# A change to a kernel

A Trainium2 kernel in raw Bass. Each change is traced through the code before it is run; then its result is given, and at the end why.

## The inputs

From the reference program:

~~~python
D_MODEL = 1024
BATCH = 1
SEQ = 256
DEPTH = 2
CHUNK = 64
LOOKBACK_CHUNKS = 8
BAND = (LOOKBACK_CHUNKS + 1) * CHUNK
N_MIXERS = 2
N_HEADS = 16
HEAD_DIM = D_MODEL // N_HEADS
MAX_REL = 128
N_REL = 2 * MAX_REL + 1
SSM_GROUP = 16
SSM_GROUPS = D_MODEL // SSM_GROUP
SSM_STATE = 64
DT_MIN = 1e-3
DT_MAX = 1e-1
N_EXPERT_GROUPS = 4
EXPERTS_PER_GROUP = 8
N_EXPERTS = N_EXPERT_GROUPS * EXPERTS_PER_GROUP
TOP_K = 2
D_EXPERT = D_MODEL // 4
RMS_EPS = 1e-6
NEG_BIG = -1e30
kernel_name = "interleaved_chunkattn_s5_hiermoe"
_drawn_inputs = setup_inputs
def setup_inputs(seed: int = 0) -> dict:
    key = jax.random.key(seed)
    ks = jax.random.split(key, 24)
    n_attn = (DEPTH + 1) // 2
    n_ssm = DEPTH // 2
    D, F = D_MODEL, D_EXPERT
    nrm = jax.random.normal
    f32 = jnp.float32
    log_step = jax.random.uniform(ks[5], (n_ssm, SSM_GROUPS), f32,
                                  float(np.log(DT_MIN)), float(np.log(DT_MAX)))
    lam_im_base = jnp.pi * jnp.arange(SSM_STATE, dtype=f32)
    return {
        "x": nrm(ks[0], (BATCH, SEQ, D), f32),
        "norm_mix": 1.0 + 0.02 * nrm(ks[1], (DEPTH, D), f32),
        "norm_ffn": 1.0 + 0.02 * nrm(ks[2], (DEPTH, D), f32),
        "norm_final": 1.0 + 0.02 * nrm(ks[3], (D,), f32),
        "attn_w_qkv": nrm(ks[4], (n_attn, D, 3 * D), f32) * D ** -0.5,
        "attn_w_o": nrm(ks[6], (n_attn, D, D), f32) * D ** -0.5,
        "attn_rel_bias": 0.1 * nrm(ks[7], (n_attn, N_HEADS, N_REL), f32),
        "ssm_lambda_re": -0.5 + 0.01 * nrm(ks[8], (n_ssm, SSM_GROUPS, SSM_STATE), f32),
        "ssm_lambda_im": lam_im_base + 0.01 * nrm(ks[9], (n_ssm, SSM_GROUPS, SSM_STATE), f32),
        "ssm_log_step": log_step,
        "ssm_b_re": nrm(ks[10], (n_ssm, SSM_GROUPS, SSM_STATE, SSM_GROUP), f32) * (2 * SSM_GROUP) ** -0.5,
        "ssm_b_im": nrm(ks[11], (n_ssm, SSM_GROUPS, SSM_STATE, SSM_GROUP), f32) * (2 * SSM_GROUP) ** -0.5,
        "ssm_c_re": nrm(ks[12], (n_ssm, SSM_GROUPS, SSM_GROUP, SSM_STATE), f32) * SSM_STATE ** -0.5,
        "ssm_c_im": nrm(ks[13], (n_ssm, SSM_GROUPS, SSM_GROUP, SSM_STATE), f32) * SSM_STATE ** -0.5,
        "ssm_d": nrm(ks[14], (n_ssm, D), f32),
        "ssm_w_out": nrm(ks[15], (n_ssm, D, 2 * D), f32) * D ** -0.5,
        "moe_w_group_router": nrm(ks[16], (DEPTH, D, N_EXPERT_GROUPS), f32) * D ** -0.5,
        "moe_b_group_router": 0.01 * nrm(ks[17], (DEPTH, N_EXPERT_GROUPS), f32),
        "moe_w_expert_router": nrm(ks[18], (DEPTH, N_EXPERT_GROUPS, D, EXPERTS_PER_GROUP), f32) * D ** -0.5,
        "moe_b_expert_router": 0.01 * nrm(ks[19], (DEPTH, N_EXPERT_GROUPS, EXPERTS_PER_GROUP), f32),
        "moe_w_gate": nrm(ks[20], (DEPTH, N_EXPERTS, D, F), f32) * D ** -0.5,
        "moe_w_up": nrm(ks[21], (DEPTH, N_EXPERTS, D, F), f32) * D ** -0.5,
        "moe_w_down": nrm(ks[22], (DEPTH, N_EXPERTS, F, D), f32) * F ** -0.5,
    }
def setup_inputs(seed=0):
    import zlib
    import numpy as np
    out = dict(_drawn_inputs(seed))
    spreads = {}
    factors = {}
    for name, (base, spread) in spreads.items():
        noise = np.random.default_rng([zlib.crc32(name.encode()), seed]).standard_normal(out[name].shape)
        drawn = base * np.exp(spread * noise) if base else spread * noise
        out[name] = __import__('jax').numpy.asarray(drawn.astype(out[name].dtype))
    for name, factor in factors.items():
        out[name] = (out[name] * factor).astype(out[name].dtype)
    return out
~~~

## The kernel

This version passes the check below. Parts that the changes do not touch are left out, as marked.

~~~python
from contextlib import ExitStack
import numpy as np
import concourse.bass as bass
from concourse import mybir
F32 = mybir.dt.float32
I32 = mybir.dt.int32
ALU = mybir.AluOpType
ACT = mybir.ActivationFunctionType
AX = mybir.AxisListType
P = 128
D = 1024
T = 256
TT = T // P
KT = D // P
H, HD = 16, 64
# ... lines 16 to 19 left out
G, GC, NS = 64, 16, 64
# ... lines 21 to 23 left out
BLK = 4
# ... lines 25 to 28 left out
E = EG * EPG
F = D // 4
FT = F // P
CAP = 32
WINDOWS = T // CAP
ROUND = P // CAP
OCT = 2 * ROUND
QS = OCT * CAP
NO = E // OCT
TAKES = OCT * 2 + ROUND
BLOCK_TURN = 3
# ... lines 40 to 43 left out
RING = 4
SLOT = 3 * D * F // P
REV = 2 * T - 1 - P
WCOL = D // RING
HPS = WCOL // P
UNITS = 6
MAT = D * F // P
GU = 2 * MAT
# ... lines 52 to 61 left out
def trunk_program(nc, a, out):
    ctx = ExitStack()
    with ctx:
        base = (nc.sbuf_base + 63) // 64 * 64
        where = [base]
        def fixed(name, shape, dt=F32):
            n = int(np.prod(shape[1:])) * 4
            t = nc.alloc_sbuf_tensor_at(name, shape, dt, offset=where[0])
            where[0] += (n + 63) // 64 * 64
            return t
        def sem(name):
            return ctx.enter_context(nc.semaphore(name))
        extra_at = where[0]
        extra = fixed("extra", [P, MAT + MAT // 2])
        ring = fixed("ring", [P, RING, SLOT])
        x = fixed("x", [P, TT, D])
        normw_at = where[0]
        normw = fixed("normw", [P, D])
        xnT_at = where[0]
        xnT = fixed("xnT", [P, KT, T])
        q4_at = where[0]
        q4 = fixed("q4", [P, 4 * T])
        par = fixed("par", [P, 5, ST])
        router_w = fixed("router_w", [P, 2, KT, NR])
        router_b = fixed("router_b", [P, 2, NR])
        normw_k = fixed("normw_k", [P, 2, KT])
        ident_pad = fixed("ident_pad", [P, LEAD + P])
        ident = ident_pad[:, LEAD:]
        before = fixed("before", [P, P])
        ones = fixed("ones", [P, P])
        slot_iota = fixed("slot_iota", [P, CAP])
        rev_e = fixed("rev_e", [P, E])
        rev_g = fixed("rev_g", [P, EG])
        small = fixed("small", [P, 12, TT])
        lam_at = where[0]
        lam = fixed("lam", [ST, 2, P])
        logstep = fixed("logstep", [ST, 2])
        rank = fixed("rank", [P, TT, E])
        gates = fixed("gates", [P, TT, E])
        route_at = where[0]
        route = fixed("route", [P, 6, TT, E])
        glog = fixed("glog", [P, TT, NR])
        gexp = fixed("gexp", [P, TT, EG])
        sel = fixed("sel", [P, TT, E])
        count_i = fixed("count_i", [P, 4], I32)
        hot = fixed("hot", [P, E])
        pick_o = fixed("pick_o", [P, TT, ROUND, CAP])
        gq_o = fixed("gq_o", [P, TT])
        gslot_o = fixed("gslot_o", [P, 1])
        sc = fixed("sc", [P, 6, ST])
        arena = where[0]
        def at(name, shape, off, dt=F32):
            return nc.alloc_sbuf_tensor_at(name, shape, dt, offset=arena + 4 * off)
        qk = at("qk", [P, 2, 4, T], 0)
        v = at("v", [P, 2, TT, WCOL], 2048)
        oT = at("oT", [P, KT, T], 3072)
        bias = at("bias", [P, H, 3 * P], 5120)
        s_sb = at("s_sb", [P, 2, 2, 3 * P], 11264)
# ... lines 120 to 133 left out
        pick = at("pick", [P, TT, OCT, CAP], 6144)
# ... lines 135 to 137 left out
        sg = at("sg", [P, 2, F], 7168)
        hid = at("hid", [P, 2, F], 7680)
        hidT = at("hidT", [P, 2, FT, P], 8192)
        gq = at("gq", [P, TT, OCT], 8704)
        gslot = at("gslot", [P, 2], 8720)
        disc = at("disc", [ST, 12, P], 17952)
        ahead_gu = [at("ahead_gu0", [P, GU], 13856), at("ahead_gu1", [P, GU], 8736)]
        ahead_gu_next = at("ahead_gu_next", [P, GU], 14880)
        sixth = over("sixth", [P, MAT], xnT_at)
        first_gate = at("first_gate", [P, MAT], 4096)
        ahead_d = [at("ahead_d0", [P, MAT], 11808), at("ahead_d1", [P, MAT], 8736 + GU)]
# ... lines 149 to 171 left out
        uT = at("uT", [P, GJ, P], 4096)
        s_in = at("s_in", [P, JP, 2, 2, NS], 2048)
        z = at("z", [P, 2, 2, 512], 2048)
        squared = [at("squared0", [P, TT, 512], 6144), at("squared1", [P, TT, 512], 4096)]
# ... lines 176 to 182 stand in the diff
        wb_dram = nc.dram_tensor("chunk_inputs", (P, 3, 2048), F32).ap()
        x_loaded, small_loaded = sem("x_loaded"), sem("small_loaded")
        raw_loaded = sem("raw_loaded")
        ahead_full = sem("ahead_full")
        rb_loaded, rev_ready, rev_stored, bias_loaded = (sem(n) for n in ("rb_loaded", "rev_ready", "rev_stored", "bias_loaded"))
        normw0_loaded, normw_loaded = sem("normw0_loaded"), sem("normw_loaded")
        const_ready, pool_chain = sem("const_ready"), sem("pool_chain")
        dve_chain = sem("dve_chain")
# ... lines 191 to 196 stand in the diff
        disc_ready, disc_curves, inv_ready = sem("disc_ready"), sem("disc_curves"), sem("inv_ready")
        const_turned, const_evac = sem("const_turned"), sem("const_evac")
        wb_stored, wb_loaded = sem("wb_stored"), sem("wb_loaded")
        maps_loaded, regrouped = sem("maps_loaded"), sem("regrouped")
# ... lines 201 to 210 left out
        rs_ready, rows_ready = sem("rs_ready"), sem("rows_ready")
# ... lines 212 to 216 left out
        class MoeSems:
            def __init__(self, tag):
# ... lines 219 to 225 left out
                self.gu_done = sem(f"gu_done_{tag}")
# ... lines 227 to 237 left out
        main = MoeSems("main")
        spill = MoeSems("spill")
        more = [MoeSems(f"more{i}") for i in range(2)]
        for i in range(2):
            more[i].window = sem(f"window_{i}")
            more[i].ring_passed = sem(f"ring_passed_{i}")
            more[i].full = sem(f"more_full{i}")
            more[i].x0 = 4
        class Pass:
            def __init__(self, S, n, rounds=2, tiles=ROUND, layer=None, octet=None, buf=0):
                self.S, self.n, self.rounds, self.tiles, self.layer = S, n, rounds, tiles, layer
                self.octet, self.spill = octet, tiles == 1
                self.k = rounds * n
                self.units = 1 if self.spill else 4
                self.rows = P
# ... lines 253 to 256 left out
                self.gslots = 1 if self.spill else ROUND
                self.table = None if self.spill else (None, 1, 2, 3)[octet or 0]
            def closes(self, r):
                return self.octet == NO - 1 and r == 1
            def downs(self, r):
                return self.k + r + 1 + (self.layer if self.octet is not None else 0)
        def layer_passes(layer):
            octs = [Pass(main, NO * layer + j, layer=layer, octet=j, buf=j % 2) for j in range(NO)]
            return octs[:2] + [Pass(spill, layer, rounds=1, tiles=1, layer=layer)] + octs[2:]
        def gate_early(p):
            return p.layer == 1 and p.octet == 0
# ... lines 268 to 278 stand in the diff
        out_rows = out[0].rearrange("(k r u) d -> u r k d", r=BLK, u=TT)
        block = ctx.enter_context(nc.Block())
        class Chain:
            def __init__(self, eng, s, start=0):
# ... lines 283 to 288 left out
        def _(sp):
# ... lines 290 to 293 left out
            def load_qkv(s):
                for i in range(3):
                    sp.dma_start(ring[:, s, :].rearrange("p (i k n) -> p i k n", i=3, k=KT)[:, i],
                                 wqkv[:, :, i * D + s * WCOL:i * D + (s + 1) * WCOL]).then_inc(slot_full[s], 16)
            def load_first():
                dst = ring[:, 0, :].rearrange("p (i k n) -> p i k n", i=3, k=KT)
                sp.dma_start(dst[:, 0], wqkv[:, :, 0:WCOL]).then_inc(second_full[0], 16)
                sp.dma_start(dst[:, 1], wqkv[:, :, D:D + WCOL]).then_inc(down_full[0], 16)
                for ks in (slice(0, 3), slice(3, 6), slice(6, KT)):
                    sp.dma_start(dst[:, 2, ks], wqkv[:, ks, 2 * D:2 * D + WCOL]).then_inc(slot_full[0], 16)
            load_first()
            sp.wait_ge(rev_stored, 16)
            def lo(heads):
                return bass.AP(tensor=rev_dram.tensor, offset=T - P + REV * heads.start,
                               ap=[[1, P], [REV, heads.stop - heads.start], [1, P]])
            def hi(heads):
                return bass.AP(tensor=rev_dram.tensor, offset=REV * heads.start,
                               ap=[[1, P], [REV, heads.stop - heads.start], [1, 2 * P]])
            def load_bias(heads, full):
                for cols, src in ((slice(0, P), lo), (slice(P, 3 * P), hi)):
                    sp.dma_start(bias[:, heads, cols], src(heads)).then_inc(full, 16)
# ... lines 315 to 339 left out
            wg = a["moe_w_gate"].rearrange("l e (p c) f -> p (l e) (c f)", p=P)
            wu = a["moe_w_up"].rearrange("l e (p c) f -> p (l e) (c f)", p=P)
            wd = a["moe_w_down"].rearrange("l e (p j) d -> p (l e) (j d)", p=P)
            def gate_up(layer, e, s, half, full, rows=slice(0, MAT)):
                src = (wg, wu)[half][:, bass.ds(E * layer + e, 1), rows].rearrange("p o n -> p (o n)")
                sp.dma_start(ring[:, s, half * MAT + rows.start:half * MAT + rows.stop], src).then_inc(full, 16)
            def down(layer, e, s, full):
                src = wd[:, bass.ds(E * layer + e, 1), :].rearrange("p o n -> p (o n)")
                sp.dma_start(ring[:, s, GU:SLOT], src).then_inc(full, 16)
            def experts(layer):
                S, k0 = main, 2 * NO * layer
                first = OCT * group_of(0)
                for s in range(RING):
# ... lines 353 to 359 stand in the diff
                def expert_at(turn, s):
                    e = OCT * group_of(turn // 2) + ROUND * (turn % 2) + s
# ... lines 362 to 388 stand in the diff
                        sp.wait_ge(main.gath_done, 4 * NO)
                        sp.dma_start(normw_b[:], norms[2].rearrange("(b o c) -> b o c", b=BLK, o=1).to_broadcast([BLK, 32, 2 * P]))\
                          .then_inc(small_loaded, 16)
                    if turn == 2 * NO - 2:
                        for half, full in enumerate((down_full, None)):
                            for _, s in downs:
                                cols = slice(512 * half, 512 * (half + 1))
                                src = wd[:, bass.ds(E * layer + expert[2 * NO - 1, s], 1), :].rearrange("p o (j d) -> p (o j) d", j=FT)
                                sp.dma_start(ring[:, s, GU:SLOT].rearrange("p (j d) -> p j d", j=FT)[:, :, cols], src[:, :, cols])\
                                  .then_inc(full[s] if full else x_loaded, 16)
                        return
                    for at in downs[held:]:
                        down(layer, expert[at], at[1], down_full[at[1]])
                    if held:
# ... lines 403 to 414 stand in the diff
                e = E * layer + OCT * group_of(0) + ROUND + 1 + layer
                sp.dma_start(extra[:, 0:MAT], wg[:, e, :]).then_inc(ahead_full, 16)
                sp.dma_start(extra[:, MAT:], wu[:, e, 0:MAT // 2]).then_inc(ahead_full, 16)
            def load_ahead(layer):
                e = E * layer + OCT * group_of(0) + ROUND
                for half, w in enumerate((wg, wu)):
                    sp.dma_start(ahead_gu[layer][:, half * MAT:(half + 1) * MAT], w[:, e, :]).then_inc(ahead_full, 16)
                sp.dma_start(ahead_d[layer][:], wd[:, e, :]).then_inc(ahead_full, 16)
                if layer:
                    for half, w in enumerate((wg, wu)):
                        sp.dma_start(ahead_gu_next[:, half * MAT:(half + 1) * MAT], w[:, e + 1, :]).then_inc(ahead_full, 16)
            def other_windows(layer):
                most = sp.value_load(count_i[0:1, layer:layer + 1], min_val=0, max_val=T)
                R = more[layer]
                with sp.If(most > CAP):
                    sp.wait_ge(main.down_done, (2 * NO + 1) * (layer + 1))
                    with sp.Fori(0, WINDOWS - 1) as w:
                        with sp.Fori(0, NO) as it:
                            for r in range(2):
                                sp.wait_ge(R.ring_passed, 2 * NO * w + 2 * it + r + 1)
                                for s in range(RING):
                                    for half in range(2):
                                        gate_up(layer, OCT * it + ROUND * r + s, s, half, R.full)
                                    down(layer, OCT * it + ROUND * r + s, s, R.full)
                    sp.wait_ge(R.down_done, 2 * NO * (WINDOWS - 1))
# ... lines 440 to 452 left out
            def load_regrouped():
                sp.wait_ge(ms_ready, 1)
                sp.wait_ge(tr_done, 4)
                rows = a["x"][0].rearrange("(k r u) d -> r k u d", r=BLK, u=TT)
                for r in range(BLK):
                    sp.dma_start(x[NK * r:NK * (r + 1)], rows[r]).then_inc(x_loaded, 16)
            load_extra(0)
            load_regrouped()
            for s in range(RING):
# ... lines 462 to 464 left out
                sp.dma_start(ring[:, s, 0:KT * WCOL].rearrange("p (k n) -> p k n", k=KT),
                             wo[:, :, s * WCOL:(s + 1) * WCOL]).then_inc(slot_full[s], 16)
                down(0, OCT * group_of(0) + s, s, down_full[s])
                gate_up(0, OCT * group_of(0) + s, s, 1, second_full[s])
# ... lines 469 to 473 left out
            sp.wait_ge(main.gu_done, 2 * NO)
            sp.wait_ge(wb_stored, 48)
            sp.dma_start(ring[:, 2, 0:4096], wb_dram[:, 0:2, :].rearrange("p i n -> p (i n)")).then_inc(wb_loaded, 16)
            sp.dma_start(ring[:, 3, 0:2048], wb_dram[:, 2, :]).then_inc(wb_loaded, 16)
            def load_wout(s):
                dst = ring[:, s, 0:KT * 2 * WCOL].rearrange("p (k h n) -> p k h n", k=KT, h=2)
                for h in range(2):
                    sp.dma_start(dst[:, :, h, :], wout[:, :, h * D + s * WCOL:h * D + (s + 1) * WCOL])\
                      .then_inc(slot_full[s], 16)
# ... lines 483 to 486 left out
            load_wout(2)
            load_wout(3)
            sp.wait_ge(y_done, 2)
            for s in range(RING):
# ... lines 491 to 496 stand in the diff
            sp.wait_ge(rows_ready, 7)
            for r in range(BLK):
                sp.dma_start(out_rows[0, r], xn[NK * r:NK * (r + 1), 0, :]).then_inc(out_stored, 16)
            sp.wait_ge(out_stored, 16 * TT * BLK)
        @block.gpsimd
        def _(pool):
            pc = Chain(pool, pool_chain)
            def load_normw(i):
                pool.wait_ge(xn_ready, 2 * i)
                pool.dma_start(normw[:], norms[i].rearrange("(o d) -> o d", o=1).to_broadcast([P, D]))\
                    .then_inc(normw_loaded, 16)
            G_ = nc.gpsimd
            def weigh_rows(layer):
                dst, last = (xn, xw)[layer], 2 * RING * (layer + 1)
                def weighed(tt, q):
                    return G_.tensor_tensor(dst[:, tt, :].rearrange("p (c q) -> p q c", c=KT)[:, q],
                                            x[:, tt, :].rearrange("p (q c) -> p q c", c=KT)[:, q],
                                            normw[:].rearrange("p (q c) -> p q c", c=KT)[:, q], ALU.mult)
# ... lines 515 to 517 left out
                weighed(1, slice(0, late))
                pool.wait_ge(mix_added, last - 1)
                weighed(0, slice(0, P)).then_inc(rows_ready, 1)
                pool.wait_ge(mix_added, last)
                weighed(1, slice(late, P)).then_inc(rows_ready, 1)
# ... lines 523 to 601 left out
            def chunk_outputs(pairs):
                pool.wait_ge(const_evac, 2)
                for i in pairs:
                    if i == 1:
                        pool.wait_ge(main.down_done, 2)
                    if i == 2:
                        pool.wait_ge(main.gu_done, 2)
# ... lines 609 to 661 left out
            def tables(sizes):
                co, si = (t[:].rearrange("p j b k -> p (j b) k") for t in (cosT, sinT))
                if sizes[0] == 1:
                    pool.wait_ge(main.gu_done, 2)
# ... lines 666 to 682 left out
            nc.gpsimd.memset(ones[:], 1.0).then_inc(const_ready, 1)
# ... lines 684 to 703 left out
            pool.wait_ge(main.first_done, 2)
# ... lines 705 to 720 left out
            pool.wait_ge(rows_ready, 3)
            for l in (5, 3, 1):
                G_.memset(toe(l, slice(0, GC * (Q - 1 - l))), 0.0)
            pool.wait_ge(xn_ready, 2 * 2 + 1)
            G_.memset(xk[:, :, :, :, 0:1], 0.0).then_inc(tables_ready, 1)
# ... lines 726 to 731 stand in the diff
            G_.tensor_tensor(xh[:], x[:, :, 0:512], normw[:, 0:512].unsqueeze(1).to_broadcast([P, TT, 512]), ALU.mult)\
              .then_inc(rows_ready, 1)
        @block.scalar
        def _(act):
            act.dma_start(rb_row[:], a["attn_rel_bias"][0]).then_inc(rb_loaded, 16)
            act.wait_ge(const_ready, 1)
            nc.scalar.activation(gq_o[:, 0:1], ones[:, 0:1], ACT.Copy)
            act.dma_start(normw_0[:], norms[0].rearrange("(p k) -> p k", p=P)).then_inc(normw0_loaded, 16)
            def square_rows():
                act.wait_ge(main.x_added, 4 * (2 * NO - 1) + 2)
                for tt in range(TT):
                    nc.scalar.activation(xn[:, tt, 512:D], x[:, tt, 0:512], ACT.Square, accum_out=small[:, 7, tt:tt + 1])
                act.wait_ge(main.x_added, 4 * (2 * NO - 1) + 3)
                nc.scalar.activation(xn[:, 0, 0:512], x[:, 0, 512:D], ACT.Square, accum_out=small[:, 0, 0:1]).then_inc(rms_ready, 1)
            def last_rows():
                act.wait_ge(rs_ready, 3)
                act.wait_ge(rows_ready, 6)
                for tt in range(TT):
                    nc.scalar.activation(xn[:, tt, 0:512], xh[:, tt, :], ACT.Copy, scale=small[:, 6, tt:tt + 1]).then_inc(rows_ready, 1)
                act.wait_ge(rows_ready, 8)
# ... lines 752 to 754 left out
            def chunk_squares(half):
                for tt in range(TT):
                    ins = nc.scalar.activation(squared[half][:, tt, :], x[:, tt, 512 * half:512 * (half + 1)], ACT.Square,
                                               accum_out=small[:, (7, 0)[half], tt:tt + 1])
                if half:
                    ins.then_inc(rms_ready, 1)
            def norm_root(i):
                act.wait_ge(ms_ready, i + 1)
                nc.scalar.activation(small[:, 2, :], small[:, 1, :], ACT.Sqrt).then_inc(rms_ready, 1)
# ... lines 764 to 786 left out
            def evac_o(hp):
                act.wait_ge(o_done, hp + 1)
                rows = ps[:, 7, 0:T].rearrange("p (t q) -> p t q", t=TT)[:, :, ::-1].rearrange("p t (k r u) -> p u r t k", r=BLK, u=TT)
# ... lines 790 to 822 left out
            def take_first(p):
                for u in range(4):
                    r, half = divmod(u, 2)
# ... lines 826 to 839 left out
            def moe_act(p, after):
                S = p.S
                slots = CAP if p.spill else P
                for r in range(p.rounds):
# ... lines 844 to 851 left out
                    if not p.spill:
                        act.wait_ge(S.gu_done, p.k + r + 1)
                        nc.scalar.activation(sg[:, r, :], ps[:, GUB, 0:F], ACT.Silu).then_inc(S.silu_done, 1)
                    early = r == p.rounds - 1 and gate_early(p)
                    if after and r == p.rounds - 1:
                        take_gathered(after, (0, 1))
# ... lines 858 to 860 left out
                    if after and r == p.rounds - 1:
                        take_gathered(after, (2, 3))
                        if after.spill:
                            act.wait_ge(after.S.gu_done, after.k + 1)
                            nc.scalar.activation(sg[:, 0, 0:F // ROUND], ps[:, GUB, 0:F // ROUND], ACT.Silu)\
                              .then_inc(after.S.silu_done, 1)
                    if early:
                        take_turned(after)
# ... lines 869 to 872 left out
                    act.wait_ge(S.down_done, p.downs(r))
                    act.wait_ge(S.gslot_ready, p.gslots * (p.n + 1))
                    if r == 1 and (p.layer, p.octet) == (0, 0):
                        act.wait_ge(disc_ready, 5)
                    if p.spill:
                        for h in (0, 1):
                            part = slice(CAP * h, CAP * (h + 1))
# ... lines 880 to 884 left out
                                             scale=p.gslot[:, r:r + 1]).then_inc(S.yh_done, 1)
                if after and not early:
                    take_turned(after)
            def moe_start(p):
                take_gathered(p, range(4))
                take_turned(p)
            def layer_moe(layer):
                nc.scalar.activation(sg[:, 0, 0:1], ones[:, 0:1], ACT.Sqrt)
                for g in range(4):
                    tt, half = divmod(g, 2)
                    act.wait_ge(tr_done, 4 * (layer + 1) + g + 1)
                    nc.scalar.copy(xnT[:, 4 * half:4 * half + 4, tt * P:(tt + 1) * P],
                                   ps[:, 1 + g, :].rearrange("p (k t) -> p k t", k=4)).then_inc(tr_evac, 1)
                norm_root(2 * layer + 1)
                act.wait_ge(rs_ready, layer + 1)
                for tt in range(TT):
                    act.wait_ge(rows_ready, 3 * layer + tt + 1)
# ... lines 902 to 910 left out
                for p, after in zip(passes, passes[1:] + [None]):
                    moe_act(p, after)
                with act.If(most > CAP):
                    with act.Fori(0, WINDOWS - 1) as w:
                        with act.Fori(0, NO) as it:
                            p = Pass(more[layer], NO * w + it)
                            moe_start(p)
                            moe_act(p, None)
                    act.wait_ge(more[layer].x_added, 4 + 4 * NO * (WINDOWS - 1))
                nc.scalar.activation(sg[:, 0, 0:1], ones[:, 0:1], ACT.Sqrt)
# ... lines 921 to 935 left out
            def copy_down(l):
                down = GC * (Q - 1 - l)
                step = P if l == 7 else 64 if l == 3 else 32
                for r0 in range(0, P - down, step):
                    nc.scalar.copy(toe(l, slice(r0 + down, r0 + down + step)), lags[r0:r0 + step]).then_inc(u_evac_a, 1)
            act.wait_ge(main.x_added, 4 * (NO - 1) + 2)
            chunk_squares(0)
            act.wait_ge(main.down_done, 2 * NO + 1)
            act.wait_ge(tab_evac, 8)
            copy_down(5)
            act.wait_ge(main.x_added, 4 * NO)
# ... lines 947 to 960 left out
            def gate(i):
# ... lines 962 to 964 left out
                nc.scalar.activation(sig[:, i % 2, :], ps[:, BANK[i], WCOL:2 * WCOL], ACT.Sigmoid).then_inc(sig_done, 1)
# ... lines 966 to 975 left out
        def _(dve):
# ... lines 977 to 981 left out
            def norm(i, first=0):
# ... lines 983 to 991 left out
                V.tensor_scalar(ms, ss, 1.0 / D, EPS, ALU.mult, ALU.add).then_inc(ms_ready, 1)
# ... lines 993 to 1093 left out
            for u in range(2 * RING):
# ... lines 1095 to 1097 left out
                V.tensor_tensor(xs, xs, ps[:, u % 7, 0:WCOL], ALU.add).then_inc(mix_added, 1)
# ... lines 1099 to 1105 left out
            def pick_gates(p, it):
                V.tensor_copy(gq[:], gates[:, :, bass.ds(OCT * it, OCT)]).then_inc(p.S.pick_ready, 1)
# ... lines 1108 to 1184 left out
            def overflow(layer):
# ... lines 1186 to 1189 left out
                first = OCT * group_of(0)
# ... lines 1191 to 1213 left out
            def take_gslot(p):
# ... lines 1215 to 1218 left out
                for h in range(ROUND):
                    part = slice(CAP * h, CAP * (h + 1))
                    V.tensor_copy(gslot[part, :], ps[part, HTB, 256 + h:256 + h + OCT + ROUND + 1:OCT + ROUND]).then_inc(p.S.gslot_ready, 1)
# ... lines 1222 to 1231 left out
            def hidden(p, r, wide):
                dve.wait_ge(p.S.silu_done, p.k + r + 1)
                V.tensor_tensor(hid[:, r, 0:wide], sg[:, r, 0:wide], ps[:, GUB, wide:2 * wide], ALU.mult).then_inc(p.S.hid_ready, 1)
            def moe_dve(p, after, next_pick=None):
# ... lines 1236 to 1238 left out
                for r in range(p.rounds):
# ... lines 1240 to 1255 left out
                    dve.wait_ge(S.down_done, p.downs(r) + p.closes(r))
# ... lines 1257 to 1275 left out
            def place_factors():
                dve.wait_ge(main.gath_done, 4 * NO)
# ... lines 1278 to 1283 left out
            def take_constants():
# ... lines 1285 to 1287 left out
                for r in range(2):
                    for half in range(2):
                        for g2 in range(2):
                            part = slice(NS * g2, NS * (g2 + 1))
                            src = ps[part, 2 * r + half, :].rearrange("p (s g c) -> p s g c", g=2, c=GC)[:, :, g2, :]
                            rows = slice(16 * half, 16 * (half + 1))
# ... lines 1294 to 1313 left out
            def layer_moe(layer):
# ... lines 1315 to 1324 left out
                with dve.If(most > CAP):
                    W = more[layer]
                    if layer:
                        dve.wait_ge(rows_ready, 6)
# ... lines 1329 to 1342 left out
                    if layer:
                        for tt in range(TT):
                            V.tensor_tensor(xh[:, tt, :], x[:, tt, 0:512], normw[:, 0:512], ALU.mult).then_inc(W.window, 1)
# ... lines 1346 to 1348 left out
            def chunk_norm():
# ... lines 1350 to 1357 left out
                dve.sem_inc(rows_ready, 1)
# ... lines 1359 to 1363 left out
                V.tensor_scalar(ms, ss, 1.0 / D, EPS, ALU.mult, ALU.add).then_inc(ms_ready, 1)
# ... lines 1365 to 1420 left out
            def glu(i):
# ... lines 1422 to 1425 left out
                V.tensor_tensor(xs, xs, sig[:, i % 2, :], ALU.add).then_inc(mix_added, 1)
# ... lines 1427 to 1435 left out
        def _(pe):
            mm = nc.tensor.matmul
            def turn_first():
                for g in range(4):
                    tt, half = divmod(g, 2)
# ... lines 1441 to 1449 left out
            def turn_rows(layer):
                for g in range(4):
                    tt, half = divmod(g, 2)
# ... lines 1453 to 1463 left out
            def qkv(u):
# ... lines 1465 to 1467 left out
                if s == 0 and c == 0:
                    pe.wait_ge(second_full[0], 16)
                if s == 0 and c == HPS:
                    pe.wait_ge(down_full[0], 16)
                if c == (0 if s else 4):
                    pe.wait_ge(slot_full[s], 48)
# ... lines 1474 to 1482 left out
            def scores(hp):
# ... lines 1484 to 1486 left out
                for h in range(2):
                    rows = slice(HD * h, HD * (h + 1))
# ... lines 1489 to 1502 left out
            def mix(hp):
# ... lines 1504 to 1507 left out
                for h in range(2):
                    rows = slice(HD * h, HD * (h + 1))
# ... lines 1510 to 1515 left out
            def project(u, kts):
                s, tt = divmod(u, TT)
                if kts[0] == 0:
                    pe.wait_ge(slot_full[s], 64)
# ... lines 1520 to 1564 left out
            def router(layer):
# ... lines 1566 to 1576 left out
                mm(ps[:, 3, E:2 * E], ones[:], sel[:, 0, :], start=False, stop=True).then_inc(rank_done, 1)
                mm(ps[:, HTB, 0:E], ones[:], sel[:, 0, :], start=True, stop=False)
                mm(ps[:, HTB, 0:E], ones[:], sel[:, 1, :], start=False, stop=True).then_inc(rank_done, 1)
# ... lines 1580 to 1607 left out
            def turn_pick(p, bank=GUB):
                rows = slice(0, p.rows)
# ... lines 1610 to 1643 left out
            def lag_products(i, banks):
                pe.wait_ge(tab_ready, i + 1)
                for st in range(JP):
                    for r in range(2):
                        for par_g, bank in enumerate(banks):
                            rows = slice(NS * par_g, NS * (par_g + 1))
                            ins = mm(ps[:, bank, GC * st:GC * (st + 1)], wbt[rows, st, r].rearrange("p m c -> p (m c)"),
                                     wC[rows, 0, r, JP * i + st, :], start=(r == 0), stop=(r == 1), tile_position=(NS * par_g, 0))
                return ins
            def regroup(blocks, done=None):
                for r in range(BLK):
                    here = slice(NK * r, NK * (r + 1))
                    for b in blocks:
                        for tt in range(TT):
                            half = 256 * (TT - 1 - tt)
                            ins = mm(ps[32 * b:32 * (b + 1), REGROUP[r], half:half + 256], ident[here, here],
                                     x[here, tt, 256 * b:256 * (b + 1)], start=True, stop=True, tile_position=(NK * r, 32 * b))
                    if done:
                        ins.then_inc(done, 1)
            def spread(some):
                for i in some:
                    l = SPREAD[i // 2]
                    if i == 4 + EARLY_SPREAD:
# ... lines 1667 to 1678 stand in the diff
            def moe_pe(p, before_p, after, passed=None):
                S, rows = p.S, slice(0, p.rows)
                def loaded(r, full):
                    if passed:
                        if full is slot_full:
                            pe.wait_ge(S.full, 16 * 3 * RING * (p.k + r + 1))
                        return
# ... lines 1686 to 1696 stand in the diff
                    for c in range(KT):
                        for h in range(ROUND):
                            ins = mm(ps[CAP * h:CAP * (h + 1), GUB, 0:F], q.xg[:, c, CAP * h:CAP * (h + 1)],
                                     ring[:, h, F * c:F * (c + 1)], start=(c == 0), stop=(c == KT - 1), tile_position=(0, CAP * h))
                    ins.then_inc(q.S.first_done, 1)
                def gate_up(r, half, done):
                    for c in range(KT):
                        if opens and (r, half, c) == (0, 0, KT // 2):
                            pe.wait_ge(S.xg_evac, 4 * p.n + 2)
                        for h in range(p.tiles):
                            w = ring[:, h, 0:GU]
                            if h == 0 and p.layer is not None and (p.octet, r) == (0, 1):
                                w = ahead_gu[p.layer]
# ... lines 1710 to 1720 stand in the diff
                                    w = sixth[:, F * c:F * (c + 1)]
                            ins = mm(ps[CAP * h:CAP * (h + 1), GUB, F * half:F * (half + 1)],
                                     p.xg[:, c, CAP * (ROUND * r + h):CAP * (ROUND * r + h + 1)], w,
                                     start=(c == 0), stop=(c == KT - 1), tile_position=(0, CAP * h))
                    ins.then_inc(done, 1)
                def turn_hidden(r):
                    pe.wait_ge(S.hid_ready, p.k + r + 1)
                    for j in range(FT):
                        if p.spill:
                            for h in range(ROUND):
                                part = slice(CAP * h, CAP * (h + 1))
                                ins = mm(ps[part, HTB, j * CAP:(j + 1) * CAP], hid[part, r, j:F // ROUND:FT], ident[part, part],
                                         start=True, stop=True, tile_position=(CAP * h, CAP * h))
                        else:
                            ins = nc.tensor.transpose(ps[:, HTB, j * P:(j + 1) * P], hid[:, r, j:F:FT], ident)
                    ins.then_inc(S.hT_done, 1)
                def down_product(r):
                    pe.wait_ge(S.hT_evac, p.k + r + 1)
                    loaded(r, down_full)
                    for j in range(FT if p.spill else 0):
                        for h in range(ROUND):
                            w = ring[:, 0, GU:SLOT].rearrange("p (j d) -> p j d", j=FT)[:, j, 256 * h:256 * (h + 1)]
# ... lines 1743 to 1787 left out
                for r in range(p.rounds):
# ... lines 1789 to 1803 left out
                    if r:
# ... lines 1805 to 1808 left out
                        elif passed:
# ... lines 1810 to 1815 left out
                    elif before_p:
# ... lines 1817 to 1827 left out
                    if not p.spill:
                        loaded(r, second_full)
                        gate_up(r, 1, S.gu_done)
                    if final and after:
                        picked(after)
                        gather(after, (0, 1))
                    if r == 0:
                        pe.wait_ge(S.gslot_ready, p.gslots * (p.n + 1))
                    turn_hidden(r)
                    if final and after:
# ... lines 1838 to 1844 stand in the diff
                        lag_products(p.table - 1, (GUB, HTB))
                        turn_chunk_inputs(0)
                    if r == 0 and p.layer == 0 and p.table == 3:
                        pe.wait_ge(tab_evac, 6)
                    if r == 1 and p.layer == 0 and p.octet == NO - 1:
                        pe.wait_ge(tab_evac, 8)
                    early = final and gate_early(p)
                    if early:
                        turn_pick(after)
                    down_product(r)
                    if early:
                        pe.wait_ge(after.S.pt_evac, after.n + 1)
                        gate_ahead(after)
# ... lines 1858 to 1866 left out
                if after and not early:
                    if after.spill:
                        pe.wait_ge(after.S.hid_ready, after.k + 1)
                    turn_pick(after)
# ... lines 1871 to 1877 left out
            def layer_moe(layer):
# ... lines 1879 to 1883 left out
                pe.wait_ge(main.pick_ready, 3 * passes[0].n + 2)
# ... lines 1885 to 1894 left out
            def windows(layer):
                with nc.body(f"pe_windows_{layer}", valid_engines=[pe.engine], parent=branch_at[layer]):
                    W = more[layer]
                    pe.wait_ge(main.x_added, 4 * NO * (layer + 1))
# ... lines 1899 to 1905 left out
                    if layer == 0:
                        pe.wait_ge(W.x_added, 4 + 4 * NO * (WINDOWS - 1))
# ... lines 1908 to 1910 left out
            pe.wait_ge(main.x_added, 4 * NO)
# ... lines 1912 to 1958 left out
            def earlier_chunks(h):
                for r in range(2):
                    pe.wait_ge(xk_ready, 2 * h + r + 1)
                    for i in range(JP // 2):
                        for b in range(BLK):
                            for par_g in range(2):
                                jp = JP // 2 * h + i
                                st = JP * b + jp
                                rows = slice(NS * par_g, NS * (par_g + 1))
# ... lines 1968 to 1978 left out
            def unit(i, h, first=False, last=False):
                s, tt = divmod(i, TT)
                if first:
                    pe.wait_ge(slot_full[s], landed(slot_full, 0, s, 2 * NO - 1) + 32)
# ... lines 1983 to 2031 left out
~~~

## The check

Each version is built for the chip and then run in the instruction-level simulator with its race detector on. The run must end, and the outputs must be finite and agree with the reference within bounds. A version can fail by a data race, a semaphore race, a deadlock, NaN or inf, wrong values, a read of memory that it has not written, or a refusal by the build. The simulator fills memory that was never written with NaN and refuses most reads of bytes that still belong to an earlier tile.

## Change 1, to the kernel above

~~~diff
--- before.py
+++ after.py
@@ -176,7 +176,9 @@
         xk = at("xk", [P, 2, JP, BLK, NK], 6144)
         y2 = over("y2", [P, 2, Q, GJ // 2, GC], xnT_at)
         yT = at("yT", [P, KT, T], 0)
-        sig = at("sig", [P, 2, WCOL], 8192)
+        sig = at("sig", [P, 2, WCOL], 18976)
+        fore_gate = at("fore_gate", [P, MAT], 6656)
+        fore_up = [None, (q4, normw)]
         assert arena + 4 * 19552 <= nc.sbuf_usable_end, (arena, nc.sbuf_usable_end)
         ps = ctx.enter_context(nc.psum_tensor("ps", [P, 8, 512], F32))
         rev_dram = nc.dram_tensor("rev_bias", (H, REV), F32).ap()
@@ -191,6 +193,8 @@
         slot_full = [sem(f"slot_full{s}") for s in range(RING)]
         second_full = [sem(f"second_full{s}") for s in range(RING)]
         down_full = [sem(f"down_full{s}") for s in range(RING)]
+        odd_full = sem("odd_full")
+        fore_full = sem("fore_full")
         ms_ready, rms_ready, xn_ready = sem("ms_ready"), sem("rms_ready"), sem("xn_ready")
         tr_done, tr_evac = sem("tr_done"), sem("tr_evac")
         qkv_done, qkv_evac = sem("qkv_done"), sem("qkv_evac")
@@ -268,11 +272,17 @@
         def group_of(octet):
             return (octet + 1) % NO
         def ahead_slots(full, layer, turn):
-            return 1 + layer + 2 * (full is slot_full) if turn == 1 else 0
+            return 1 + layer + 2 * (full is slot_full) + (layer == 1 and full is second_full) if turn == 1 else 0
         def landed(full, layer, s, turn):
             loads = sum(2 * NO - (s < ahead_slots(full, i, 1)) for i in range(layer))
-            loads += turn + 1 - (turn >= 1 and s < ahead_slots(full, layer, 1))
+            if layer and full is slot_full:
+                loads += turn // 2 + (s != 1)
+            else:
+                loads += turn + 1 - (turn >= 1 and s < ahead_slots(full, layer, 1))
             return 16 * loads + (64 + 32 * layer if full is slot_full else 16 * (s == 0))
+        def odd_gates(layer, turn):
+            return layer == 1 and turn >= 3 and turn % 2 == 1
+        odd_gate = [ahead_gu[1][:, 0:MAT], ahead_gu[1][:, MAT:], ahead_gu_next[:, 0:MAT], ahead_gu_next[:, MAT:]]
         def toe(l, part=slice(0, P)):
             return ring[part, l // 2, GU + D * (l % 2):GU + D * (l % 2 + 1)]
         norms = [a["norm_mix"][0], a["norm_ffn"][0], a["norm_mix"][1], a["norm_ffn"][1], a["norm_final"]]
@@ -353,7 +363,7 @@
                     sp.wait_ge(mix_done, 2 * RING * layer + TT * (s + 1))
                     if layer and s == 0:
                         gate_up(layer, first + ROUND + RING - 1, s, 0, sixth_full)
-                    else:
+                    elif not (layer and s == 1):
                         gate_up(layer, first + s, s, 0, slot_full[s])
                     if layer:
                         gate_up(layer, first + s, s, 1, second_full[s])
@@ -362,27 +372,38 @@
                     if turn < 2:
                         return e
                     return sp.value_load(taken[0:1, e:e + 1], min_val=0, max_val=E - 1)
+                def load_gate(at, e):
+                    turn, s = at
+                    if odd_gates(layer, turn):
+                        sp.dma_start(odd_gate[s], wg[:, bass.ds(E * layer + e, 1), :].rearrange("p o n -> p (o n)")).then_inc(odd_full, 16)
+                    else:
+                        gate_up(layer, e, s, 0, slot_full[s])
                 def places(turn, full):
                     kept = ahead_slots(full, layer, 1)
-                    if layer and full is slot_full and turn < 2:
-                        return [(2, s) for s in reversed(range(1, RING))] if turn == 0 else [(2, 0)]
+                    if layer and full is slot_full:
+                        if turn < 2:
+                            return [(2, 3), (2, 2)] if turn == 0 else [(2, 0)]
+                        return [(turn + 2, s) for s in range(RING)] if turn + 2 < 2 * NO else []
                     if turn == 0:
                         return [(1, s) for s in range(kept, RING)] + [(2, s) for s in reversed(range(kept))]
                     return [(turn + 1, s) for s in range(kept if turn == 1 else 0, RING)]
                 def load_behind(turn):
                     gates, ups, downs = (places(turn, full) for full in (slot_full, second_full, down_full))
-                    expert = {at: expert_at(*at) for at in dict.fromkeys(gates + ups)}
+                    behind_ups = [(3, s) for s in range(RING)] if layer and turn == 1 else []
+                    expert = {at: expert_at(*at) for at in dict.fromkeys(gates + ups + downs + behind_ups)}
                     held = turn == BLOCK_TURN
                     sp.wait_ge(S.first_done, k0 + turn + 1)
                     for at in gates[held:]:
-                        gate_up(layer, expert[at], at[1], 0, slot_full[at[1]])
+                        load_gate(at, expert[at])
                     sp.wait_ge(S.gu_done, k0 + turn + 1)
                     for at in ups[held:]:
-                        rows = slice(MAT // 2, MAT) if at == (1, 1 + layer) else slice(0, MAT)
+                        rows = slice(MAT // 2, MAT) if at == (1, 1 + 2 * layer) else slice(0, MAT)
                         gate_up(layer, expert[at], at[1], 1, second_full[at[1]], rows)
+                    for at in behind_ups:
+                        load_gate(at, expert[at])
                     if held:
                         sp.wait_ge(spill.gu_done, layer + 1)
-                        gate_up(layer, expert[gates[0]], 0, 0, slot_full[0])
+                        load_gate(gates[0], expert[gates[0]])
                         gate_up(layer, expert[ups[0]], 0, 1, second_full[0])
                     sp.wait_ge(S.down_done, k0 + turn + 1 + layer)
                     if turn == 2 * NO - 2 and layer == 0:
@@ -403,12 +424,18 @@
                         sp.wait_ge(spill.down_done, layer + 1)
                         down(layer, expert[downs[0]], 0, down_full[0])
                 if layer:
+                    sp.wait_ge(rows_ready, 5)
+                    sp.dma_start(fore_up[1][1][:], wu[:, E * layer + first + ROUND + 3, 0:MAT // 2]).then_inc(ahead_full, 16)
+                    sp.wait_ge(ms_ready, 4)
+                    sp.dma_start(fore_up[1][0][:], wu[:, E * layer + first + ROUND + 2, MAT // 2:MAT]).then_inc(ahead_full, 16)
                     sp.wait_ge(xn_ready, 2 * 2 + 2 * 2)
                     sp.dma_start(first_gate[:], wg[:, E * layer + first, :]).then_inc(slot_full[0], 16)
                 sp.wait_ge(logit_done, layer + 1)
                 src = (wg[:, first + ROUND + 2, :], wd[:, E * layer + first + ROUND + 1, :])[layer]
                 sp.dma_start(sixth[:], src).then_inc(sixth_full, 16)
                 sp.wait_ge(count_ready, layer + 1)
+                if layer:
+                    gate_up(layer, expert_at(2, 1), 1, 0, slot_full[1])
                 for turn in range(2 * NO - 1):
                     load_behind(turn)
             def load_extra(layer):
@@ -491,6 +518,7 @@
                 down(1, OCT * group_of(0) + s, s, down_full[s])
             load_ahead(1)
             load_extra(1)
+            sp.dma_start(fore_gate[:], wg[:, E + OCT * group_of(0) + 1, :]).then_inc(fore_full, 16)
             experts(1)
             other_windows(1)
             sp.wait_ge(xn_ready, 2 * 4 + 1)
@@ -726,6 +754,7 @@
             pool.wait_ge(xk_ready, 4)
             load_normw(3)
             weigh_rows(1)
+            pool.wait_ge(main.gu_done, 2 * NO + 2)
             load_normw(4)
             pool.wait_ge(normw_loaded, 16 * 3)
             pool.wait_ge(main.x_added, 4 * (2 * NO - 1) + 2)
@@ -1667,12 +1696,15 @@
                         pe.wait_ge(u_evac_a, TOE_COPIES + EARLY_SPREAD + 1)
                     mm(ps[:, BANK[4 + i % 4], :], ident_pad[:, GC * l:GC * l + P],
                        lags[:, 512 * (i % 2):512 * (i % 2 + 1)], start=True, stop=True).then_inc(toe_done, 1)
-            def block_gate_up(done):
+            def block_gate_up(layer, done):
                 n = F // ROUND
                 for half in range(2):
                     for c in range(KT):
                         for h in range(ROUND):
-                            w = ring[:, 0, half * MAT:(half + 1) * MAT].rearrange("p (c f) -> p c f", c=KT)
+                            w = ring[:, 0, half * MAT:(half + 1) * MAT]
+                            if half == 0 and odd_gates(layer, BLOCK_TURN):
+                                w = odd_gate[0]
+                            w = w.rearrange("p (c f) -> p c f", c=KT)
                             ins = mm(ps[CAP * h:CAP * (h + 1), GUB, n * half:n * (half + 1)], xg_o[:, c, :],
                                      w[:, c, n * h:n * (h + 1)], start=(c == 0), stop=(c == KT - 1), tile_position=(0, CAP * h))
                 ins.then_inc(done, 1)
@@ -1686,11 +1718,17 @@
                     turn = BLOCK_TURN if p.spill else 2 * p.octet + r
                     kept = ahead_slots(full, p.layer, turn)
                     if kept:
-                        pe.wait_ge(ahead_full, (80, 192)[p.layer])
+                        pe.wait_ge(ahead_full, (80, 224)[p.layer])
                         if full is slot_full or (p.layer and full is down_full):
                             pe.wait_ge(sixth_full, (16, 48)[p.layer])
+                    if full is slot_full and odd_gates(p.layer, turn):
+                        pe.wait_ge(odd_full, 16 * RING * (turn // 2))
+                        return
                     for s in range(kept, p.tiles):
-                        pe.wait_ge(full[s], landed(full, p.layer, s, turn))
+                        if full is slot_full and (p.layer, turn, s) == (1, 0, 1):
+                            pe.wait_ge(fore_full, 16)
+                        else:
+                            pe.wait_ge(full[s], landed(full, p.layer, s, turn))
                 def gate_ahead(q):
                     for s in range(ROUND):
                         pe.wait_ge(slot_full[s], landed(slot_full, q.layer, s, 2 * q.octet))
@@ -1710,11 +1748,17 @@
                             if h == 1 and p.layer == 1 and not p.spill and (p.octet, r) == (0, 1):
                                 w = ahead_gu_next
                             w = w[:, half * MAT + F * c:half * MAT + F * (c + 1)]
+                            if half == 0 and p.octet is not None and odd_gates(p.layer, 2 * p.octet + r):
+                                w = odd_gate[h][:, F * c:F * (c + 1)]
                             if p.layer is not None and (p.octet, r, h) == (0, 1, 1 + p.layer) and (half == 0 or c < KT // 2):
                                 w = extra[:, half * MAT + F * c:half * MAT + F * (c + 1)]
+                            if half == 1 and (p.layer, p.octet, r) == (1, 0, 1) and (h, c // 4) in ((2, 1), (3, 0)):
+                                w = fore_up[1][h - 2][:, F * (c % 4):F * (c % 4 + 1)]
                             if half == 0 and p.layer is not None and p.octet == 0:
                                 if (p.layer, r, h) == (1, 0, 0):
                                     w = first_gate[:, F * c:F * (c + 1)]
+                                if (p.layer, r, h) == (1, 0, 1):
+                                    w = fore_gate[:, F * c:F * (c + 1)]
                                 if (p.layer, r, h) == (1, 1, RING - 1):
                                     w = ring[:, 0, F * c:F * (c + 1)]
                                 if (p.layer, r, h) == (0, 1, 2):
@@ -1838,7 +1882,7 @@
                         gather(after, (2, 3))
                         pe.wait_ge(after.S.xg_evac, after.units * (after.n + 1))
                         if after.spill:
-                            block_gate_up(after.S.gu_done)
+                            block_gate_up(after.layer, after.S.gu_done)
                     if r == 0 and p.layer == 0 and p.table and p.table < 3:
                         pe.wait_ge(before_p.S.x_added, 4 * before_p.n + 4)
                         pe.wait_ge(S.hT_evac, p.k + 1)
~~~

### Trace

1. The hunks, in order.
- Names: `sig` moves from 8192 to 18976. `fore_gate` is new at 6656. `fore_up` aliases `q4` and `normw`.
- Semaphores `odd_full` and `fore_full` are added.
- `ahead_slots`, `landed`, `odd_gates` and `odd_gate` change the counts. Layer 1 odd turns from 3 on take gates from `ahead_gu[1]` and `ahead_gu_next`.
- SP `experts`: slot 1's first gate load is skipped in layer 1. `load_gate`, `places` and `behind_ups` are reworked.
- SP adds two `fore_up` loads and a load of turn 2's gate into slot 1.
- SP adds the `fore_gate` DMA after `load_extra(1)`.
- Pool: a `gu_done` wait is put before `load_normw(4)`.
- PE: `block_gate_up` takes a layer; `loaded` and `gate_up` select the new operands.

2. Sizes. MAT = 1024·256/128 = 2048, GU = 4096, SLOT = 6144, and there are 2·NO = 8 turns. `sig` covers 512 floats, 18976..19488, below 19552. `ahead_gu_next` is 14880..18976, so the two abut. `disc` starts at 17952 and overlaps `sig` as it already overlapped `ahead_gu_next`. The space assertion is unchanged.

3. Do the layer 1 gate counts match? After the layer 0 term, slot 0 gets `first_gate` as load 1; `landed` at turn 0 gives 0 + 1. Slot 1 gets none at turn 0, where PE waits `fore_full` 16, and its turn 2 load is number 1; the formula gives 1 + 0. Slots 2 and 3 get load 1 at the start and load 2 from `places(0)`; turn 2 gives 1 + 1. Turn 4 comes from `places(2)`, with counts 3, 2, 3, 3, and turn 6 from `places(4)`, one more each. All agree.

4. Odd gates. Turn 3 is loaded by `behind_ups` at turn 1 after `gu_done`, when `ahead_gu[1]` and `ahead_gu_next` have been read. PE waits `odd_full` at 16·4·1 = 64. Turn 5 comes from turn 3, where entry 0 is held for `spill.gu_done`; the wait is 128. Turn 7 waits 192, with loads from turn 5. The spill pass reads `odd_gate[0]`, which still holds turn 3's expert. At turn 6 `gates` is empty, and `expert[2 * NO - 1, s]` exists because `downs` now joins the dictionary. This closes.

5. Up halves. `ahead_slots` for `second_full` at layer 1, turn 1 gives 3, so only slot 3 loads, with rows MAT//2..MAT, since `(1, 1 + 2 * layer)` is (1, 3). The lower half of expert 3 is in `normw` (1024 floats). The upper half of expert 2 is in `q4` (1024 floats), its lower half in `extra`. The selector `((2, 1), (3, 0))` matches. `ahead_full`: layer 0 has 5 loads, 80; layer 1 has 7 + 2, so 80 + 144 = 224, as waited.

6. Does `normw` get overwritten too early or refilled too early? The SP load waits `rows_ready` 5, the second signal of `weigh_rows(1)` when layer 0's two and `chunk_norm`'s one come first. `load_normw(4)` now waits `main.gu_done` 2·NO + 2 = 10, which is the end of layer 1 turn 1's up product. That protects the PE read. The other users of `q4` are left out, so nothing is concluded there beyond its `ms_ready` wait.

7. `fore_gate` covers 6656..8704. Among its neighbours by printed offset are `sg` 7168..7680, `hid` 7680..8192 and `hidT` 8192..8704. All three lie inside it. Does anything write them between the DMA and the turn 0 gate product? The normal Silu write `sg[:, r, :]` waits `S.gu_done >= p.k + r + 1`, after the gate product, so that write is safe, and `hid` and `hidT` follow it.

8. There is another write of `sg`. ACT's `layer_moe(layer)` opens with `nc.scalar.activation(sg[:, 0, 0:1], ones[:, 0:1], ACT.Sqrt)`, ahead of any wait in that function. It runs on all 128 partitions at float offset 7168, which is `fore_gate` column 512: c = 2, f = 0. The function is parametrised for layer 1 (`3 * layer`, `2 * layer + 1`), so this line executes there too; the call itself is left out.

9. Can it be ordered before the DMA? SP issues the `fore_gate` DMA after `sp.wait_ge(y_done, 2)`, the four `down` loads, `load_ahead(1)` and `load_extra(1)`. None of the printed lines there waits on ACT reaching `layer_moe(1)`. SP first waits `mix_done` inside `experts(1)`, after the DMA is issued. On ACT, the preamble comes behind the `gate(i)` sigmoids, which serve the output product that follows the y stage.

10. Can it be ordered after the DMA? Only PE waits `fore_full`, in `loaded` at layer 1, turn 0. ACT's line has no wait, and the gating units are tied to the `wout` loads, not to `fore_full`. The Trainium skill's DMA page says that only the full completion semaphore shows the data has landed, so queue position orders nothing here. Two writes, one by DMA and one by ACT, hit the same bytes with no order between them.

11. Effect on data: if ACT writes last, sqrt(1) = 1.0 replaces one weight per partition of expert 1's gate, column 0. If the DMA lands last, the values are right. PE's read is also unordered with the ACT write only if `tr_done`/`tr_evac` did not intervene; those come after the preamble in ACT's order, so the write/write pair is the certain fault.

12. Before this change the preamble was harmless at that point: `xk` at 6144 was finished and no weight lived in 7168..7680. Moving `sig` from 8192 cleared only the top quarter of `fore_gate`'s span. What lies at 6656..7168 is left out.

13. Weighing: the counts close, and no deadlock appears on the printed lines. The unordered `fore_gate` DMA against ACT's `sg[:, 0, 0:1]` write exists on every schedule, so the race detector should report it first; wrong values are the lesser possibility. The forecast is a data race.

Verdict before the run: it fails with a data race (chance of passing: 14 in 100).

### Result

The version failed with a data race.

~~~text
RaceCondition: Single-core race (core 0)
WRITE(sg_102) without proper synchronization with prior op WRITE(fore_gate_146) that updates fore_full to 16, but this WRITE only waited on fore_full >= 0. The prior op is SDMA packets on HWDGE queue of SP (qSPDynamicHW) engines 0,1,2,3,4,5,6,7,8,9,10,11,12,13,14,15 (#177 on engine 0).
Prior Instruction I-840 :  SP DMACopy out=[dt.float32@fore_gate_146_set:[[2048, 128], [1, 2048]]] in=[dt.float32@in_moe_w_gate_set+10747904:[[2048, 128], [1, 2048]]] queue=qSPDynamicHW mode=Copy oob_is_err=True cce_op=AluOpType.bypass single_packet=False ant_dge_precooked=True  update:S[fore_full]+=16
Current Instruction I-2687 : ACT Activation out=[dt.float32@sg_102_set:[[512, 128], [1, 1]]] in=[dt.float32@ones_61_set:[[128, 128], [1, 1]], 0, 1, 0] func=ActivationFunctionType.Sqrt 
~~~

## Trying a fix

Steps 8 to 10 found this fault: I-840 is the `fore_gate` load on `fore_full`, and I-2687 is ACT's table preload into `sg[:, 0, 0:1]`, which waited on `fore_full >= 0`. A wait on `fore_full` would still let 1.0 overwrite a weight, so the preload is given another destination; `gq_o[:, 0:1]` already serves ACT's opening dummy activation.

~~~diff
--- before.py
+++ after.py
@@ -919,5 +919,5 @@
                 take_turned(p)
             def layer_moe(layer):
-                nc.scalar.activation(sg[:, 0, 0:1], ones[:, 0:1], ACT.Sqrt)
+                nc.scalar.activation(gq_o[:, 0:1], ones[:, 0:1], ACT.Sqrt)
                 for g in range(4):
                     tt, half = divmod(g, 2)
~~~

`gq_o` is a fixed tile outside the arena, so the preload no longer meets `fore_gate`. Its layer 0 use should be over, and its next fill likely follows `norm_root`'s `rms_ready`. The preload closing layer 0 precedes the DMA, and layer 1's follows PE's reads, so both stay. Two hidden risks remain: a tile at 6656..7168, and another preload of `sg` in the left-out lines before turn 0's gate product. Chance of passing: 60 in 100.

The patched version passed the check.

The run confirms that the moved preload and the rest of change 1 pass the check together; it was not made on a chip. The patch cures the fault, since the preload leaves the weight's bytes without a new wait, and it gives up no overlap. That `gq_o` is free at both calls was a guess at left-out lines, which the passed check, its race detector and its comparison of values together, bears out. The same activation that closes `layer_moe` still writes `sg`, and drew no report.

## Why change 1 failed

The deciding rule is the message's: an engine's write to a DMA's bytes that is not ordered before the DMA must be ordered after its completion, for instance by a wait on `fore_full`. Here even that wait would not do, since the bytes hold a live weight until turn 0's gate product. In the kernel before the change no printed weight load targeted these bytes, which protected the same ACT line.

A chip can be harmed. The Trainium skill's DMA page says that only the full increment shows data landed; if the ACT write lands last, one gate weight per partition becomes sqrt(1) = 1.0 (not run).

The trace in hindsight. Step 8 decided it, with steps 9 and 10 finding no order on either side. That the reported activation is the opening line of `layer_moe` follows from the patched version, which changes that line alone and passes.

Step 4, "exists because `downs` now joins the dictionary": false, since at turn 6 `ups` already gives (7, 0) to (7, 3). The addition is needed in layer 1 at turn 0, where only `downs` has (1, 2), and at turn 1, where only `downs` has (2, 2).

Step 11, "expert 1's gate": false; it is slot 1, expert 8 + 1 = 9 of layer 1. Step 5, "expert 3" and "expert 2": false in the same way; they are slots 3 and 2 of turn 1, experts 8 + 4 + 3 = 15 and 8 + 4 + 2 = 14 of layer 1.

Step 12, "What lies at 6656..7168 is left out": false; `squared[0]` is printed at 6144 with 1024 floats, so 6144..7168, and `bias` spans 5120..11264.

Step 12's claim that `xk` was finished, and step 8's call for layer 1, rested on left-out lines. Step 6 left `q4`'s other users open; the patched version keeps the `q4` load and drew no report.

To carry over. When a prefetch DMA is placed over scratch buffers, list every other write to those buffers, dummy activations that only warm a table included, and find what orders each either before the DMA's issue or after the last read of the loaded data. A write ordered only after the DMA's completion ends the race with the DMA but can still destroy the data before its use.
